# A change to a kernel

A Trainium2 kernel in raw Bass. Each change is traced through the code before it is run; then its result is given, and at the end why.

## The inputs

From the reference program:

~~~python
D_MODEL = 2048
BATCH = 1
SEQ = 256
DEPTH = 1
HEAD_DIM = 128
N_HEADS = D_MODEL // HEAD_DIM
MIX_W = N_HEADS * HEAD_DIM
A_HEADS = 3 * N_HEADS // 8
C_HEADS = N_HEADS // 4
B_HEADS = N_HEADS - A_HEADS - C_HEADS
A_W = A_HEADS * HEAD_DIM
B_W = B_HEADS * HEAD_DIM
C_W = C_HEADS * HEAD_DIM
DIL_PATTERNS = ((128, 1), (512, 4), (2048, 16))
BAND_BLK = 128
NSA_KV = 2
NSA_GROUP = B_HEADS // NSA_KV
KV_W = NSA_KV * HEAD_DIM
CMP_LEN = 32
CMP_STRIDE = 16
SLC_LEN = 64
SLC_TOPN = 8
NSA_WINDOW = 512
FORCE = 1e4
MOBA_BLK = 256
MOBA_TOPK = 3
GATHER_QBLK = 16
REL_BUCKETS = 32
REL_MAX_DIST = 1024
PEER_HEADS = 8
PEER_NKEYS = 128
PEER_EXPERTS = PEER_NKEYS * PEER_NKEYS
PEER_DQ = 256
PEER_TOPK = 16
PEER_TOKBLK = 128
PLE_DIM = 256
EPS = 1e-6
PROJ_SPLITS = (A_W, A_W, A_W, B_W, KV_W, KV_W, KV_W, KV_W, KV_W, KV_W, 3 * B_HEADS, C_W, C_W, C_W)
PROJ_COLS = sum(PROJ_SPLITS)
PROJ_BOUNDS = tuple(int(c) for c in np.cumsum(PROJ_SPLITS)[:-1])
_drawn_inputs = setup_inputs
def setup_inputs(seed: int = 0) -> dict:
    key = jax.random.key(seed)
    k = jax.random.split(key, 20)
    f32 = jnp.float32
    def nrm(kk, shape, scale):
        return jax.random.normal(kk, shape, f32) * scale
    return {
        'x': nrm(k[0], (BATCH, SEQ, D_MODEL), 1.0),
        'p': nrm(k[1], (DEPTH, BATCH, SEQ, PLE_DIM), 1.0),
        'ln_mix': 1.0 + nrm(k[2], (DEPTH, D_MODEL), 0.02),
        'w_in': nrm(k[3], (DEPTH, D_MODEL, PROJ_COLS), D_MODEL ** -0.5),
        'cmp_wk': nrm(k[4], (DEPTH, CMP_LEN, HEAD_DIM, HEAD_DIM), (CMP_LEN * HEAD_DIM) ** -0.5),
        'cmp_wv': nrm(k[5], (DEPTH, CMP_LEN, HEAD_DIM, HEAD_DIM), (CMP_LEN * HEAD_DIM) ** -0.5),
        'cmp_pos': nrm(k[6], (DEPTH, CMP_LEN, HEAD_DIM), 0.1),
        'out_norm': 1.0 + nrm(k[7], (DEPTH, MIX_W), 0.02),
        'w_out': nrm(k[8], (DEPTH, MIX_W, D_MODEL), MIX_W ** -0.5),
        'rel_bias': nrm(k[9], (REL_BUCKETS, N_HEADS), 0.5),
        'ln_ffn': 1.0 + nrm(k[10], (DEPTH, D_MODEL), 0.02),
        'peer_wq': nrm(k[11], (DEPTH, D_MODEL, PEER_HEADS * PEER_DQ), D_MODEL ** -0.5),
        'peer_keys': nrm(k[12], (DEPTH, PEER_HEADS, 2, PEER_NKEYS, PEER_DQ // 2), (PEER_DQ // 2) ** -0.5),
        'peer_u': nrm(k[13], (DEPTH, PEER_EXPERTS, D_MODEL), D_MODEL ** -0.5),
        'peer_v': nrm(k[14], (DEPTH, PEER_EXPERTS, D_MODEL), PEER_HEADS ** -0.5),
        'ln_ple': 1.0 + nrm(k[15], (DEPTH, D_MODEL), 0.02),
        'ple_gate': nrm(k[16], (DEPTH, D_MODEL, D_MODEL), D_MODEL ** -0.5),
        'ple_proj': nrm(k[17], (DEPTH, PLE_DIM, D_MODEL), PLE_DIM ** -0.5),
        'ln_final': 1.0 + nrm(k[18], (D_MODEL,), 0.02),
    }
def setup_inputs(seed=0):
    import zlib
    import numpy as np
    out = dict(_drawn_inputs(seed))
    spreads = {}
    factors = {'out_norm': 2.83, 'ln_ffn': 8.617, 'ln_ple': 64.0, 'ln_final': 8.126}
    for name, (base, spread) in spreads.items():
        noise = np.random.default_rng([zlib.crc32(name.encode()), seed]).standard_normal(out[name].shape)
        drawn = base * np.exp(spread * noise) if base else spread * noise
        out[name] = __import__('jax').numpy.asarray(drawn.astype(out[name].dtype))
    for name, factor in factors.items():
        out[name] = (out[name] * factor).astype(out[name].dtype)
    return out
~~~

## The kernel

This version passes the check below. Parts that the changes do not touch are left out, as marked.

~~~python
import math
import numpy as np
import concourse.bass as bass
from concourse import mybir
SEQ, D, HD = 256, 2048, 128
P = 128
TT = SEQ // P
KT = D // P
A_H, B_H, C_H, KV = 6, 6, 4, 2
NH = A_H + B_H + C_H
GROUP = B_H // KV
GATES = 3 * B_H
# ... lines 13 to 15 left out
PEER_H, NKEYS, TOPK = 8, 128, 16
# ... lines 17 to 31 left out
IN_ORDER = [KC // 2, VC // 2, *range(QB // 2, KC // 2), KS // 2, VS // 2, KW // 2, VW // 2,
            *[(u + 2 * n) // 2 for n in range(A_H // 2) for u in (QA, KA, VA)],
            QC // 2, KCC // 2, QC // 2 + 1, KCC // 2 + 1, VCC // 2, VCC // 2 + 1]
AT_GROUP = {g: n for n, g in enumerate(IN_ORDER)}
# ... lines 36 to 40 left out
RING = 4
GRING = 8
SLOTS = PEER_H * TOPK
VBLK = 3
# ... lines 45 to 53 stand in the diff
    dist = 255 - np.arange(RLEN)
    d = np.maximum(dist, 0)
    exact = BUCKETS // 2
# ... lines 57 to 63 left out
    count = (dist <= 128).astype(int) + (dist % 4 == 0) + (dist % 16 == 0)
    dilated = np.where((dist >= 0) & (count > 0), np.log(np.maximum(count, 1)), NEG)
# ... lines 66 to 68 left out
def calls():
    out = []
    for h in range(B_H):
        g = h // GROUP
        out.append((QB + h, KS + g, VS + g, A_H + h, A_H + h, "full", 3 * h + 1, True, False))
        out.append((QB + h, KW + g, VW + g, A_H + h, A_H + h, "full", 3 * h + 2, False, False))
        out.append((QB + h, g, g, A_H + h, A_H + h, "cmp", 3 * h, False, True))
    for h in range(A_H):
        out.append((QA + h, KA + h, VA + h, h, h, "full", None, True, True))
    for h in range(C_H):
        out.append((QC + h, KCC + h, VCC + h, A_H + B_H + h, A_H + B_H + h, "full", None, True, True))
    return out
class Steps:
    def __init__(self, eng, sem):
        self.eng, self.sem, self.n, self.base = eng, sem, 0, 0
# ... lines 84 to 88 left out
    def wait_apart(self):
        self.wait()
        self.eng.nop(nofuse=True)
    def enter(self, turn, per_turn):
        self.before, self.per_turn = self.n, per_turn
        self.base, self.n = self.before + turn * per_turn, 0
    def leave(self, turns):
        assert self.n == self.per_turn, (self.n, self.per_turn)
        self.base, self.n = 0, self.before + turns * self.per_turn
def build(nc, x, p, ln_mix, w_in, cmp_wk, cmp_wv, cmp_pos, out_norm, w_out, rel_bias, ln_ffn, peer_wq,
          peer_keys, peer_u, ln_ple, ple_gate, ple_proj, ln_final, table, xt, gmix_in, v_gathered, v_dense, out):
# ... lines 100 to 103 left out
    def at(name, offset, shape, dt=fp32):
        return nc.alloc_sbuf_tensor_at(name, shape, dt, offset=base + offset)
    def placer(start):
        cursor = [start]
        def place(name, shape, dt=fp32):
            o = cursor[0]
            cursor[0] += -(-int(np.prod(shape[1:])) * size[dt] // 32) * 32
            return at(name, o, shape, dt)
        return place, cursor
    KB = 1024
    hres = at("hres", 0, [P, TT, D])
# ... lines 115 to 140 left out
    keyst = at("keyst", 190 * KB, [P, 2 * PEER_H, NKEYS])
    scores = at("scores", 168 * KB, [P, TT * PEER_H, 2, NKEYS])
    keys = at("keys", 176 * KB, [P, 2 * PEER_H, HD])
    pproj = [at(f"pproj{k}", (160, 32)[k] * KB, [P, D]) for k in range(PLE // P)]
    pp_keep = at("pp_keep", 16 * KB, [P, TT, D])
    pp_made = at("pp_made", 56 * KB, [P, TT, D])
    ptile = at("ptile", 40 * KB, [P, TT, PLE])
    ptt = at("ptt", 42 * KB, [P, PLE // P, SEQ])
    spread = at("spread", 32 * KB, [P, TT, NKEYS, P])
    rows = [at(f"rows{r}", (96 + 8 * r) * KB, [P, D]) for r in range(GRING)]
# ... lines 151 to 169 stand in the diff
    place, cursor = placer(172 * KB)
    wg = place("wg", [P, KT, GATES])
    wghi = place("wghi", [P, KT, GATES], f32r)
# ... lines 173 to 175 left out
    assert cursor[0] <= 184 * KB
    place, cursor = placer(188 * KB)
# ... lines 178 to 183 left out
    assert cursor[0] <= 200 * KB, cursor[0]
    place, cursor = placer(184 * KB)
    s1 = place("s1", [P, 2, NKEYS])
    s2 = place("s2", [P, 2, NKEYS])
    cand = place("cand", [P, TOPK, TOPK])
    cand2 = place("cand2", [P, TOPK, TOPK])
    pick = place("pick", [P, 2, TOPK, TOPK])
    assert cursor[0] <= 190 * KB
    place, cursor = placer(200 * KB)
    ident = place("ident", [P, P])
    ones = place("ones", [P, P])
# ... lines 195 to 201 stand in the diff
    topf = place("topf", [P, 2, TOPK])
    best = place("best", [P, TOPK])
    bestj = place("bestj", [P, TOPK], u32)
    bidx = place("bidx", [P, 2, TOPK], u32)
    bidxf = place("bidxf", [P, 2, TOPK])
# ... lines 207 to 216 left out
    picked = place("picked", [P, 2, TOPK])
    nbest = place("nbest", [P, 1])
    iota = place("iota", [P, NKEYS])
    expert = [place(f"expert{b}", [P, TOPK], i32) for b in range(2)]
    gsum = [place(f"gsum{b}", [P, 1]) for b in range(2)]
    gexp = [place(f"gexp{b}", [P, TOPK]) for b in range(2)]
    dots = [place(f"dots{b}", [P, TOPK]) for b in range(2)]
    gel = [place(f"gel{b}", [P, TOPK]) for b in range(2)]
# ... lines 225 to 227 left out
    vidx = [place(f"vidx{r}", [P, TT, VBODY // 2], i32) for r in range(2)]
    assert base + cursor[0] <= nc.sbuf_usable_end, (base + cursor[0], nc.sbuf_usable_end)
# ... lines 230 to 233 left out
    iotap = bank[2][:, 0:NKEYS]
# ... lines 235 to 238 left out
    ppdram = nc.dram_tensor("p_projected", (P, TT, D), fp32, kind="Internal").ap()
    def sem(name):
        return nc.alloc_semaphore(name)
# ... lines 242 to 264 left out
    TURNS_BEFORE = {s: sum(NG[t] // 2 for t in stages[:n]) for n, s in enumerate(stages)}
# ... lines 266 to 280 left out
    fetched = [sem(f"rows_fetched{r}") for r in range(GRING)]
    eaten = sem("rows_used")
    gelu_ready = sem("gelu_ready")
    tsl_mm, tsl_sb = [[sem(f"{n}{t}") for t in range(TT)] for n in ("slots_transposed", "slots_copied")]
    hot_dist, hot_unit = sem("hot_distances"), sem("hot_units")
# ... lines 286 to 292 stand in the diff
    U_FETCHES = PEER_H * TT * TOPK // GRING
    coef_ready, pp_out, pp_in, p_in = sem("coef_ready"), sem("pp_out"), sem("pp_in"), sem("p_in")
    pt2_mm, pt2_sb, pp_mm, pp_sb = sem("p_transposed"), sem("p_copied"), sem("pp_mm"), sem("pp_sb")
    ple_added, out_sem = sem("ple_added"), sem("out_written")
# ... lines 297 to 303 stand in the diff
    CMP_PARTS = 4
    CALL_AT = {2 * AT_GROUP[VW // 2] + 2 + c: c for c in range(3 * B_H + A_H)}
    CALL_AT |= {2 * AT_GROUP[KCC // 2 + 1] + 1 + n: 3 * B_H + A_H + n for n in range(C_H)}
# ... lines 307 to 313 left out
    for c, call in enumerate(CALLS):
        if call[7]:
            HEAD_ORD[call[4]] = len(HEAD_ORD)
    LAST = {c: call[4] for c, call in enumerate(CALLS) if call[8]}
# ... lines 318 to 322 left out
    PEER_STEPS = TT * PEER_H
    PAIRS = PEER_STEPS // 2
    HALF = PAIRS // TT
# ... lines 326 to 332 stand in the diff
        return chunk_tile[:, :, :].rearrange("p (a b) c -> p a (b c)", b=2)
    def group_sum(stage, g):
        n, h = divmod(g, 2)
# ... lines 336 to 344 left out
    with block:
        @block.sync
        def _(sp):
# ... lines 348 to 350 left out
            def stream(stage, ngroups, after=None, between=None):
# ... lines 352 to 354 left out
                def turn(i, peeled, narrow=False):
                    for r in range(RING):
                        if not peeled:
                            sp.wait_ge(lo_ready[stage], i * RING + r - RING + 1)
                        elif after:
                            sp.wait_ge(lo_ready[after], 2 * NG[after] - RING + r + 1)
                        col = (2 * i + r // 2) * CHUNK_C
                        if stage == "gate" and not peeled:
                            sp.nop(nofuse=True)
                        if narrow:
                            sp.dma_start(raw[r][:, :, :], view[:, r % 2, :, bass.ds(col, CHUNK_C)])\
                                .then_inc(landed[r], 16)
                        else:
                            sp.dma_start(wide(raw[r]), wide_view[:, r, :, bass.ds(2 * i * CHUNK_C, 2 * CHUNK_C)])\
                                .then_inc(landed[r], 16)
                turn(0, True)
                if between:
                    between()
                if stage == "gate":
                    sp.wait_ge(clo_ready, NKEYS)
                    sp.wait_ge(pp_out, 16)
                    sp.dma_start(pp[:, :, :], ppdram).then_inc(pp_in, 16)
                for i in range(1, ngroups // 2):
                    turn(i, False, narrow=i >= WIDE_TURNS)
            for n in range(IN_CHUNKS):
                g, half, r = IN_ORDER[n // 2], n % 2, n % RING
# ... lines 381 to 383 left out
                rows_ = slice(half * CHUNK_K * P, (half + 1) * CHUNK_K * P)
# ... lines 385 to 389 left out
                if n in CMP_LOAD_AT:
                    kv, part = divmod(CMP_LOAD_AT.index(n), 2)
# ... lines 392 to 396 left out
            def x_once_more():
                sp.wait_ge(s_pv, NC_)
                for tt in range(TT):
                    sp.dma_start(hres[:, tt, :], x[0, tt * P:(tt + 1) * P, :]).then_inc(x_in, 16)
            stream("out", NG["out"], after="in", between=x_once_more)
# ... lines 402 to 419 left out
                    .then_inc(wq_landed[slot], 16)
            sp.wait_ge(norm_done["ffn"], 1 + 4 * TT)
            sp.wait_ge(mm_done["wq"], RING * NG["wq"])
# ... lines 423 to 445 stand in the diff
                for tt in range(TT):
                    cols = slice(half * D // 2, (half + 1) * D // 2)
                    sp.wait_ge(fin_done[half], (tt + 1) * (half + 1))
# ... lines 449 to 451 left out
        def _(pool):
# ... lines 453 to 455 left out
            pool.iota(iota[:, :], [[1, NKEYS]], base=0, channel_multiplier=0,
# ... lines 457 to 467 left out
            for n, g in enumerate((ln_ffn, ln_ple)):
# ... lines 469 to 479 left out
            for kv, unit in ((0, KC), (1, VC)):
                for g in range(KV):
                    a = pr[:, unit + g, :]
                    win = bass.AP(tensor=a.tensor, offset=a.offset, ap=[a.ap[0], [1, CMP_LEN], [CMP_STRIDE, NCMP]])
# ... lines 484 to 489 left out
            tile1 = bass.AP(tensor=rdram.tensor, offset=P - 1, ap=[shift, heads, [1, SEQ]])
            tile0 = bass.AP(tensor=rdram.tensor, offset=SEQ - 1, ap=[shift, heads, [1, P]])
# ... lines 492 to 521 left out
            def look_up():
                ps.did(pool.tensor_tensor(pick[:, :, :, :], pick[:, :, :, :],
                                          topf[:, :, None, :].broadcast_to([P, 2, TOPK, TOPK]), ALU.mult))
                ps.wait_apart()
            def name_experts(s, b):
                slots = bass.ds(s * TOPK, TOPK)
# ... lines 528 to 533 left out
                ps.did(pool.tensor_scalar(bidxf[:, 0, :], picked[:, 0, :], float(NKEYS), None, ALU.mult))
# ... lines 535 to 542 left out
            def fetch(pairs, peeled, last=False, ring=rows):
                for b in range(2):
                    s = pairs * 2 + b
                    if not peeled and b == 0:
                        pool.nop(nofuse=True)
                    for k in range(TOPK):
                        slot = k % GRING
                        if not (peeled and b == 0 and k < GRING):
                            pool.wait_ge(eaten, s * TOPK + k - GRING + 1)
                        pool.nop(nofuse=True)
                        dst = ring[slot]
                        pool.indirect_dma_start(dst[:, :], None, peer_u[0],
                                                bass.IndirectOffsetOnAxis(ap=expert[b][:, k:k + 1], axis=0))\
                            .then_inc(fetched[slot], 16)
# ... lines 557 to 568 left out
            with pool.Fori(2, PAIRS - 1) as i:
                ps.enter(i - 2, 2 * PICK_STEPS)
                fetch(i, False)
# ... lines 572 to 597 stand in the diff
                pool.wait_ge(hot2_ready, 2 * q + 1)
                pool.nop(nofuse=True)
                pool.tensor_tensor(hot2[1][m][:, :, :], hot2[1][m][:, :, :],
                                   tsl[1][:, 2, bass.ds(TOKB * q, TOKB)][:, :, None].broadcast_to([P, TOKB, NKEYS]),
# ... lines 602 to 604 left out
                weigh_hots(0, m)
            with pool.Fori(1, SPREADS // 4) as i:
                for m in range(4):
# ... lines 608 to 620 stand in the diff
            for g in range(NG["gate"] - 1):
                pool.wait_ge(ple_added, g + 1)
                cols = slice(g * CHUNK_C, (g + 1) * CHUNK_C)
                pool.tensor_tensor(xn[:, :, cols], hres[:, :, cols],
                                   gain[:, None, cols].broadcast_to([P, TT, CHUNK_C]), ALU.mult).then_inc(gained, 1)
        @block.scalar
        def _(act):
            def take_hi(c):
                act.wait_ge(norm_done["mix"], c + 1)
                act.copy(xthi[:, c * XK:(c + 1) * XK, :], xnt[:, c * XK:(c + 1) * XK, :]).then_inc(tr_hi["mix"], 1)
            def split_hi(stage, turn, r, peeled):
                act.wait_ge(landed[r], 16 * (TURNS_BEFORE[stage] + turn + 1))
                if not (peeled and r < 2):
                    act.wait_ge(mm_done[stage], RING * turn + r - 1)
                act.copy(whi[r % 2][:, :, :], raw[r][:, :, :]).then_inc(hi_ready[stage], 1)
            def run(stage, take, presplit=0, beside_first=None, beside=None, after_splits=None):
                def turn(i, peeled, last=False):
                    if not peeled or presplit < 1:
                        split_hi(stage, i, 0, peeled)
                    if not peeled and take:
                        take(2 * i - 1, 1)
                    if not peeled or presplit < 2:
                        split_hi(stage, i, 1, peeled)
                    if peeled and beside_first:
# ... lines 645 to 647 left out
                    split_hi(stage, i, 2, peeled)
                    if take:
                        take(2 * i, 0)
                    split_hi(stage, i, 3, peeled)
                turns = NG[stage] // 2
                turn(0, True)
                with act.Fori(1, turns - 1) as i:
                    turn(i, False)
                turn(turns - 1, False, last=True)
# ... lines 657 to 672 left out
            def gate_weights_hi():
                act.wait_ge(wg_in, 16)
                act.copy(wghi[:, :, :], wg[:, :, :]).then_inc(gate_hi, 1)
# ... lines 676 to 695 left out
            def copy_pt(c):
# ... lines 697 to 700 left out
                act.copy(pts[c % 2][0:rows_, 0:w], bank[4][0:rows_, 0:w]).then_inc(s_pts, 1)
            def head_out(c):
                h = LAST[c]
                act.wait_ge(s_pv, c + 1)
                act.copy(pr[:, Q_UNIT[h], :], bank[6 + HEAD_ORD[h] % 2][:, 0:SEQ]).then_inc(s_ot, 1)
# ... lines 706 to 714 left out
            def y_high(n):
# ... lines 716 to 718 left out
                act.copy(xthi[:, a:b, :], heads(n, Q_UNIT)).then_inc(y_hi, 1)
# ... lines 720 to 781 left out
            def take_queries(g):
# ... lines 783 to 785 left out
                act.copy(qt[:, g % 4, :, :], bank[g % 2][:, :].rearrange("p (u t) -> p u t", u=2)).then_inc(evac["wq"], 1)
# ... lines 787 to 803 left out
            def copy_x(tt):
                act.copy(xps[tt][:, :], xn[:, tt, :]).then_inc(x_copied, 1)
# ... lines 806 to 809 left out
            def gelu(turn, b):
                act.wait_ge(eaten, (2 * turn + b + 1) * TOPK)
# ... lines 812 to 846 left out
            for k in range(PLE // P):
                act.wait_ge(pt2_mm, k + 1)
                act.copy(ptt[:, k, :], bank[2 + k][:, 0:SEQ]).then_inc(pt2_sb, 1)
            for n in range(8):
                act.wait_ge(pp_mm, n + 1)
                tt, cb = n // 4, n % 4
                act.copy(pp_made[:, tt, cb * 512:(cb + 1) * 512], bank[n % 2][:, :]).then_inc(pp_sb, 1)
            gelu(1, 1)
            act.wait_ge(pp_sb, 8)
# ... lines 856 to 858 left out
            for tt in range(TT):
                act.copy(pp_keep[:, tt, :], pp_made[:, tt, :]).then_inc(pp_sb, 1)
# ... lines 861 to 864 left out
            def tile0_hots(q, m, peeled):
# ... lines 866 to 868 left out
                for c in range(2):
                    for a in range(TOKB):
                        act.activation(h[c][:, a, :], iota[:, :], ACT.Abs, scale=-1.0,
                                       bias=tsl[0][:, c, bass.ds(TOKB * q + a, 1)]).then_inc(hot_dist, 1)
# ... lines 873 to 878 left out
                for a in range(TOKB):
                    act.activation(h[1][:, a, :], h[1][:, a, :], ACT.Copy,
                                   scale=tsl[0][:, 2, bass.ds(TOKB * q + a, 1)]).then_inc(hot_ready, 1)
            def peer(i, spreading, last, first=False):
                for b in range(2):
# ... lines 884 to 887 left out
                    if spreading:
                        q = (2 * (i - HALF) + b) * PER_STEP
                        for m in range(PER_STEP):
                            tile0_hots(q + m, m, first and b == 0)
# ... lines 892 to 895 left out
            with act.Fori(2, HALF) as i:
                peer(i, False, False)
            act.wait_ge(tsl_mm[0], 1)
            act.copy(tsl[0][:, :, :], bank[5][:, 0:3 * P].rearrange("p (a t) -> p a t", a=3)).then_inc(tsl_sb[0], 1)
            act.wait_ge(pp_sb, 8 + TT)
            act.wait_ge(tsl_sb[0], 1)
            peer(HALF, True, False, first=True)
            with act.Fori(HALF + 1, PAIRS - 1) as i:
# ... lines 904 to 906 left out
            act.copy(tsl[1][:, :, :], bank[5][:, 0:3 * P].rearrange("p (a t) -> p a t", a=3)).then_inc(tsl_sb[1], 1)
            with act.Fori(0, SPREADS // 4) as i:
# ... lines 909 to 911 left out
            def v_halves(i, r, peeled=False):
                c = VBODY * i + r
                if peeled and r == 0:
                    act.wait_ge(pp_out, 16)
                if not (peeled and r < 2):
# ... lines 917 to 931 stand in the diff
            act.wait_ge(small_sb, 3)
            for n, blk in enumerate(T_BLOCKS):
                for j in range(2):
# ... lines 935 to 939 left out
            act.wait_ge(v_used, TT * SLOTS)
            act.wait_ge(sums_added, TT * VBLK)
            for tt in range(TT):
                act.activation(squares[:, tt, :], hres[:, tt, :], ACT.Square, accum_out=ssq[:, tt:tt + 1])\
# ... lines 944 to 947 left out
            def group_squares(group):
                cols = bass.ds(group * CHUNK_C, CHUNK_C)
                for tt in range(TT):
                    act.activation(squares[:, tt, cols], hres[:, tt, cols], ACT.Square,
                                   accum_out=ssqs[:, tt, bass.ds(group, 1)]).then_inc(ple_sq, 1)
            def sigmoid_out(group, parity):
                act.wait_ge(mm_done["gate"], products_for(group))
                first = isinstance(group, int) and group == 0
                if not first:
# ... lines 957 to 961 left out
                if not first:
# ... lines 963 to 980 left out
        def _(dve):
# ... lines 982 to 1202 left out
            def split_pairs(s):
                st.wait()
                dve.tensor_scalar(bidx[:, 0, :], bestj[:, :], 4, None, ALU.logical_shift_right).then_inc(chosen, 1)
                dve.tensor_scalar(bidx[:, 1, :], bestj[:, :], TOPK - 1, None, ALU.bitwise_and).then_inc(chosen, 1)
            ROUTE_STEPS = 2 + 2 + 3 + 1 + 3 + 1
            def tile1_hots(i, m, peeled):
# ... lines 1209 to 1211 left out
                for c, hot in ((1, hot2[1][m]), (0, hot1[1][m])):
                    dve.tensor_tensor(hot[:, :, :], iotap[:, None, :].broadcast_to([P, TOKB, NKEYS]),
                                      tsl[1][:, c, bass.ds(TOKB * q, TOKB)][:, :, None]
                                      .broadcast_to([P, TOKB, NKEYS]), ALU.is_equal).then_inc(hot2_ready, 1)
# ... lines 1216 to 1223 left out
            def peer_step(turn, b, tt, first=False, last=False, ring=rows):
                s = 2 * turn + b
                for k in range(TOPK):
                    dve.wait_ge(fetched[k % GRING], (s * (TOPK // GRING) + k // GRING + 1) * 16)
                    r = ring[k % GRING]
                    dve.scalar_tensor_tensor(out=r[:, :], in0=r[:, :], scalar=1.0, in1=xps[tt][:, :], op0=ALU.mult,
                                             op1=ALU.mult, accum_out=dots[b][:, k:k + 1]).then_inc(eaten, 1)
# ... lines 1231 to 1289 left out
            peer_step(0, 0, 0, first=True, ring=early_rows)
# ... lines 1291 to 1293 left out
            with dve.Fori(2, HALF) as i:
# ... lines 1295 to 1299 left out
            with dve.Fori(HALF, PAIRS - 1) as i:
# ... lines 1301 to 1306 left out
            coefficients(PEER_STEPS - 1, 1)
            dve.wait_ge(eaten, PEER_STEPS * TOPK)
# ... lines 1309 to 1313 left out
            with dve.Fori(1, SPREADS // 4) as i:
                for m in range(4):
                    tile1_hots(i, m, False)
# ... lines 1317 to 1326 stand in the diff
                c = VBODY * i + r
                dve.wait_ge(chi_ready, c + 1)
                if not (peeled and r < 2):
                    dve.wait_ge(v_hi_mm, c - 1)
                dve.tensor_tensor(clo[r % 2][:, :, :], spread[:, :, bass.ds(c, 1), :].rearrange("p a o t -> p a (o t)"),
# ... lines 1332 to 1338 stand in the diff
                v_lows(0, r, True)
# ... lines 1340 to 1345 stand in the diff
                    cols = hres[:, tt, VGATH + v_blocks[b].start:VGATH + v_blocks[b].stop]
                    dve.tensor_tensor(cols, cols, bank[tt * VBLK + VBLK - 1 - b][:, 0:VCOLS[b]], ALU.add)\
                        .then_inc(sums_added, 1)
            dve.wait_ge(small_sb, 3)
            for n, blk in enumerate(T_BLOCKS):
# ... lines 1351 to 1362 left out
            def add_ple(group, parity):
                dve.wait_ge(evac["gate"], TT * group + TT)
                cols = bass.ds(group * CHUNK_C, CHUNK_C)
# ... lines 1366 to 1368 left out
                dve.tensor_tensor(hres[:, :, cols], hres[:, :, cols], g, ALU.add).then_inc(ple_added, 1)
# ... lines 1370 to 1404 left out
        def _(pe):
            def wide_chunk(stage, i, r):
# ... lines 1407 to 1412 left out
                for k in range(CHUNK_K // 2):
                    kk = r * CHUNK_K // 2 + k
                    for u in range(TT):
                        cols = slice(u * P, (u + 1) * P)
                        dst = bank[WIDE_BANKS[stage][i % 2][u]][:, :]
# ... lines 1418 to 1422 left out
            def chunk(stage, i, r):
# ... lines 1424 to 1427 left out
                for k in range(CHUNK_K):
                    kk = r % 2 * CHUNK_K + k
                    for u in range(2):
# ... lines 1431 to 1434 left out
                        dst = acc[:, u * SEQ:(u + 1) * SEQ]
# ... lines 1436 to 1456 left out
            def in_chunk(j):
                n, half = j // 2, j % 2
# ... lines 1459 to 1536 left out
            def score(c):
# ... lines 1538 to 1540 left out
                dst = bank[2 + c % 2]
# ... lines 1542 to 1553 left out
            def transpose_probs(c):
# ... lines 1555 to 1558 left out
                dst, pr_ = bank[4], pb[c % 3]
# ... lines 1560 to 1566 left out
            def values(c):
                _, _, v, _, h, kind, _, first, final = CALLS[c]
# ... lines 1569 to 1576 left out
                dst, pt = bank[6 + n % 2], pts[c % 2]
# ... lines 1578 to 1689 left out
            for n in range(8):
                tt, cb = n // 4, n % 4
                if n >= 2:
                    pe.wait_ge(pp_sb, n - 1)
# ... lines 1694 to 1697 left out
            def transpose_slots(tt):
                pe.wait_ge(coef_ready, (tt + 1) * PEER_H)
                cols = slice(tt * SLOTS, (tt + 1) * SLOTS)
                for a, src in enumerate((slot_idx[:, 0, cols], slot_idx[:, 1, cols], slot_coef[:, cols])):
                    last = pe.transpose(bank[5][:, a * P:(a + 1) * P], src, ident[:, :])
                last.then_inc(tsl_mm[tt], 1)
            def spread_group(tt, i, m, peeled):
# ... lines 1705 to 1710 left out
                if not peeled:
# ... lines 1712 to 1716 left out
            for tt in range(TT):
# ... lines 1718 to 1720 left out
                with pe.Fori(1, SPREADS // HOTS[tt]) as i:
# ... lines 1722 to 1725 left out
            def v_products(i, r, first=False):
                c = VBODY * i + r
                pe.wait_ge(vhi_ready, c + 1)
                for x in (chi[r % 2], clo[r % 2]):
                    if x is clo[r % 2]:
                        pe.wait_ge(clo_ready, c + 1)
                    for tt in range(TT):
                        for b in range(VBLK):
                            dst, cols = v_block(tt, b)
                            last = pe.matmul(dst, x[:, tt, :], vhi[r % 2][:, cols], start=first and x is chi[0],
                                             stop=False, skip_group_check=True)
                last.then_inc(v_hi_mm, 1)
                pe.wait_ge(vlo_ready, c + 1)
# ... lines 1739 to 1763 stand in the diff
            for n, blk in enumerate(T_BLOCKS):
                if n == 0:
                    pe.wait_ge(v_used, TT * SLOTS)
# ... lines 1767 to 1770 left out
                for j in range(2):
                    for u in range(2):
                        k = 4 * blk + 2 * j + u
                        for tt in range(TT):
                            last = pe.transpose(bank[T_BANKS[n % 2][j]][:, u * SEQ + tt * P:u * SEQ + (tt + 1) * P],
                                                hres[:, tt, k * P:(k + 1) * P], ident[:, :])
# ... lines 1777 to 1786 left out
def kernel(**inputs):
# ... lines 1788 to 1791 left out
    for name in NAMES:
        a = np.ascontiguousarray(inputs[name])
        arrays[f"{name}_dram"] = a
        args.append(nc.dram_tensor(f"{name}_dram", a.shape, mybir.dt.from_np(a.dtype), kind="ExternalInput").ap())
    arrays["table_dram"] = bias_table()
# ... lines 1797 to 1804 stand in the diff
    args.append(nc.dram_tensor("out_dram", (1, SEQ, D), mybir.dt.float32, kind="ExternalOutput").ap())
    build(nc, *args)
    r = run(nc, [arrays], core_ids=[0])
    return r.results[0]["out_dram"]
~~~

## The check

Each version is built for the chip and then run in the instruction-level simulator with its race detector on. The run must end, and the outputs must be finite and agree with the reference within bounds. A version can fail by a data race, a semaphore race, a deadlock, NaN or inf, wrong values, a read of memory that it has not written, or a refusal by the build. The simulator fills memory that was never written with NaN and refuses most reads of bytes that still belong to an earlier tile.

## Change 1, to the kernel above

~~~diff
--- before.py
+++ after.py
@@ -45,9 +45,9 @@
 VGATH = 672
 VDENSE = D - VGATH
 VCOLS = [460, 458, 458]
-VRING = 4
-VROWS = 8
-VBODY = 8
+VPAIRS = 3
+VBODY = 2 * VPAIRS
+VROWS0, VROWS = 4, 6
 TOKB = 4
 RLEN = 384
 def bias_table():
@@ -151,19 +151,23 @@
     early_rows = rows[:5] + [at(f"early_rows{r}", (72 + 8 * (r - 5)) * KB, [P, D]) for r in range(5, GRING)]
     HOTS = [2, 4]
     o_spread = [190 * KB, 160 * KB]
-    tsl = [at("tsl0", 198 * KB, [P, 3, P]), at("tsl1", 201 * KB, [P, 3, P])]
+    tsl = [at(f"tsl{t}", 198 * KB, [P, 3, P]) for t in range(TT)]
     hot1 = [[at(f"hot1_{t}_{b}", o_spread[t] + 2 * b * KB, [P, TOKB, NKEYS]) for b in range(HOTS[t])]
             for t in range(TT)]
     hot2 = [[at(f"hot2_{t}_{b}", o_spread[t] + 2 * (HOTS[t] + b) * KB, [P, TOKB, NKEYS]) for b in range(HOTS[t])]
             for t in range(TT)]
-    vraw = [at(f"vraw{r}", 176 * KB + 4 * VDENSE * r, [P, VDENSE]) for r in range(VRING)]
-    vlo = [at(f"vlo{r}", 176 * KB + 4 * VDENSE * r, [P, VDENSE], f32r) for r in range(VRING)]
+    o_pair = [176 * KB, 176 * KB + 8 * VDENSE, 16 * KB]
+    vpair = [at(f"vpair{b}", o_pair[b], [P, 2 * VDENSE]) for b in range(VPAIRS)]
+    vraw = [vpair[r // 2][:, r % 2 * VDENSE:(r % 2 + 1) * VDENSE] for r in range(VBODY)]
+    vlo = [at(f"vlo{r}", o_pair[r // 2] + r % 2 * 4 * VDENSE, [P, VDENSE], f32r) for r in range(VBODY)]
     vhi = [at(f"vhi{b}", 160 * KB + 4 * VDENSE * b, [P, VDENSE], f32r) for b in range(2)]
-    vrow = [at(f"vrow{r}", 16 * KB + 4 * VGATH * r, [P, VGATH]) for r in range(5)]
-    vrow += [at(f"vrow{r}", 160 * KB + 8 * VDENSE + 4 * VGATH * (r - 5), [P, VGATH]) for r in (5, 6)]
-    chi = [at(f"chi{b}", 16 * KB + 20 * VGATH + b * KB, [P, TT, P], f32r) for b in range(2)]
-    clo = [at(f"clo{b}", 176 * KB + 4 * VRING * VDENSE + b * KB, [P, TT, P], f32r) for b in range(2)]
-    assert 8 * VDENSE + 8 * VGATH <= 16 * KB and 4 * VRING * VDENSE + 2 * KB <= 24 * KB and 20 * VGATH + 2 * KB <= 16 * KB
+    chi = [at(f"chi{b}", 16 * KB + 8 * VDENSE + b * KB, [P, TT, P], f32r) for b in range(2)]
+    clo = [at(f"clo{b}", 176 * KB + 16 * VDENSE + b * KB, [P, TT, P], f32r) for b in range(2)]
+    vrow = [at("vrow0", 18 * KB + 8 * VDENSE, [P, VGATH]), None]
+    vrow += [at(f"vrow{2 + n}", 160 * KB + 8 * VDENSE + 4 * VGATH * n, [P, VGATH]) for n in range(2)]
+    vrow += [at(f"vrow{4 + t}", (32 + 64 * t) * KB, [P, VGATH]) for t in range(TT)]
+    assert 8 * VDENSE + 8 * VGATH <= 16 * KB and 16 * VDENSE + 2 * KB <= 24 * KB
+    assert 8 * VDENSE + 2 * KB + 4 * VGATH <= 16 * KB and VGATH <= VBODY * P
     pp = at("pp", 136 * KB, [P, TT, D])
     squares = at("squares", 160 * KB, [P, TT, D])
     sig = [at(f"sig{b}", (152 + 2 * b) * KB, [P, TT * CHUNK_C]) for b in range(2)]
@@ -195,7 +199,7 @@
     posn = at("posn", 200 * KB + 1024, [CMP_LEN, HD])
     ongn = at("ongn", 200 * KB + 1536, [NH, HD])
     gainn = at("gainn", 200 * KB + 2048, [2 * KT, HD])
-    vrow.append(at("vrow_last", cursor[0], [P, VGATH]))
+    vrow[1] = at("vrow1", cursor[0], [P, VGATH])
     slot_idx = place("slot_idx", [P, 2, TT * SLOTS])
     top = place("top", [P, 2, TOPK])
     topi = place("topi", [P, 2, TOPK], u32)
@@ -286,7 +290,7 @@
     hot_ready, weighted = sem("tile0_one_hots"), sem("tile1_weighted_one_hots")
     hot2_ready = sem("tile1_one_hots")
     spread_mm, spread_sb = [[sem(f"{n}{t}") for t in range(TT)] for n in ("spread_products", "spread_copied")]
-    v_landed = [sem(f"v_landed{r}") for r in range(VRING)]
+    v_landed = [sem(f"v_pair_landed{b}") for b in range(VPAIRS)]
     chi_ready, clo_ready, vhi_ready, vlo_ready = sem("chi_ready"), sem("clo_ready"), sem("vhi_ready"), sem("vlo_ready")
     v_hi_mm, v_lo_mm = sem("v_hi_products"), sem("v_lo_products")
     vidx_ready, v_used = sem("vidx_ready"), sem("v_rows_used")
@@ -297,7 +301,7 @@
     fin_root, v_final, sums_added = sem("final_root"), sem("v_last_products"), sem("v_sums_added")
     ple_sq, gained, fin_done = sem("ple_squares"), sem("gain_applied"), [sem(f"final_half{h}") for h in range(2)]
     T_BLOCKS = (0, 1, 2, 3)
-    FIRST_OVER_HOTS = (5, 6, 7)
+    FIRST_OVER_HOTS = (2, 3)
     T_BANKS = [(6, 7), (2, 5)]
     CALLS = calls()
     NC_ = len(CALLS)
@@ -326,7 +330,7 @@
     SPREADS = P // TOKB
     PER_STEP = SPREADS // PEER_H
     PICK_AT = 13
-    V_TURNS = NKEYS // VBODY
+    V_TURNS, V_TAIL = divmod(NKEYS, VBODY)
     WIDE_TURNS = 3
     WIDE_BANKS = {"out": [(0, 1), (4, 5)], "gate": [(0, 1), (3, 4)]}
     def wide(chunk_tile):
@@ -423,23 +427,23 @@
             sp.dma_start(ptile[:, :, :], p[0, 0].rearrange("(t q) c -> q t c", q=P)).then_inc(p_in, 16)
             sp.wait_ge(routed, PEER_STEPS)
             sp.wait_ge(spread_sb[0], SPREADS)
-            vview = v_dense.rearrange("(c q) d -> q c d", q=P)
-            def v_load(c, r):
-                sp.dma_start(vraw[r % VRING][:, :], vview[:, bass.ds(c, 1), :]
-                             .rearrange("q o d -> q (o d)")).then_inc(v_landed[r % VRING], 16)
-            for c in range(VBODY):
-                if c >= VRING:
-                    sp.wait_ge(v_lo_mm, c - VRING + 1)
-                v_load(c, c)
-                if c == VRING - 1:
-                    sp.wait_ge(pp_sb, 8 + TT)
-                    sp.wait_ge(eaten, PEER_STEPS * TOPK)
-                    sp.dma_start(ppdram, pp_keep[:, :, :]).then_inc(pp_out, 16)
+            def v_load(n, b):
+                sp.dma_start(vpair[b][:, :], v_dense[bass.ds(n, 1), :, :].rearrange("o q d -> q (o d)"))\
+                    .then_inc(v_landed[b], 16)
+            v_load(0, 0)
+            v_load(1, 1)
+            sp.wait_ge(pp_sb, 8 + TT)
+            sp.wait_ge(eaten, PEER_STEPS * TOPK)
+            sp.dma_start(ppdram, pp_keep[:, :, :]).then_inc(pp_out, 16)
+            sp.wait_ge(pp_out, 16)
+            v_load(2, 2)
             with sp.Fori(1, V_TURNS) as i:
-                for r in range(VBODY):
-                    sp.wait_ge(v_lo_mm, VBODY * i + r - VRING + 1)
-                    v_load(VBODY * i + r, r)
-            sp.wait_ge(clo_ready, NKEYS - VRING)
+                for b in range(VPAIRS):
+                    sp.wait_ge(v_lo_mm, VBODY * i + 2 * b + 2 - VBODY)
+                    v_load(VPAIRS * i + b, b)
+            sp.wait_ge(v_lo_mm, VBODY * V_TURNS + 2 - VBODY)
+            v_load(VPAIRS * V_TURNS, 0)
+            sp.wait_ge(clo_ready, NKEYS - 4)
             stream("gate", NG["gate"])
             sp.dma_start(gain[:, :], ln_final[None, :].partition_broadcast(P)).then_inc(gain_in, 16)
             for half in range(2):
@@ -572,26 +576,32 @@
             ps.leave(PAIRS - 3)
             fetch(PAIRS - 1, False, last=True)
             by_tile = slot_row[:, :].rearrange("p (t s) -> p t s", t=TT)
-            def v_index(i, half):
-                pool.tensor_copy(vidx[half][:, :, :], by_tile[:, :, bass.ds(VBODY * i + half * VBODY // 2, VBODY // 2)])\
+            def v_index(i, half, count=VBODY // 2):
+                pool.tensor_copy(vidx[half][:, :, 0:count], by_tile[:, :, bass.ds(VBODY * i + half * VBODY // 2, count)])\
                     .then_inc(vidx_ready, 1)
-            def v_fetch(i, half, first=False, last=False):
-                idx, count = vidx[half], VBODY // 2
-                c0 = VBODY * i + half * count
+            def v_fetch(turn, i, half, count=VBODY // 2, after=VBODY // 2):
                 pool.wait_ge(vidx_ready, 2 * i + half + 1)
                 pool.nop(nofuse=True)
                 for j in range(TT * count):
-                    if first and j in FIRST_OVER_HOTS:
+                    n = TT * half * VBODY // 2 + j
+                    b = n % (VROWS0 if turn == 0 else VROWS)
+                    if turn == 0 and n in FIRST_OVER_HOTS:
                         pool.wait_ge(hot2_ready, 2 * SPREADS)
                         pool.wait_ge(spread_sb[1], SPREADS)
-                    if not first and j % TT == 0:
-                        pool.wait_ge(v_used, TT * c0 + j + TT - VROWS)
-                        pool.nop(nofuse=True)
-                    pool.indirect_dma_start(vrow[j][:, :], None, v_gathered,
-                                            bass.IndirectOffsetOnAxis(ap=idx[:, j % TT, j // TT:j // TT + 1], axis=0))\
-                        .then_inc(fetched[j], 16)
-                    if j == VROWS - TT and not (last and half == 1):
-                        v_index(i + half, 1 - half)
+                    if turn == 0 and n >= VROWS0:
+                        pool.wait_ge(v_used, n - VROWS0 + 1)
+                    elif turn == 1 and n < VROWS0:
+                        pool.wait_ge(v_used, TT * VBODY - VROWS0 + n + 1)
+                    elif turn == 1 and n < VROWS:
+                        pool.wait_ge(clo_ready, VBODY)
+                    elif turn >= 1:
+                        pool.wait_ge(v_used, TT * VBODY * i + n - VROWS + 1)
+                    pool.nop(nofuse=True)
+                    pool.indirect_dma_start(vrow[b][:, :], None, v_gathered,
+                                            bass.IndirectOffsetOnAxis(ap=vidx[half][:, j % TT, j // TT:j // TT + 1], axis=0))\
+                        .then_inc(fetched[b], 16)
+                    if j == TT * count - TT and after:
+                        v_index(i + half, 1 - half, after)
             pool.wait_ge(eaten, PEER_STEPS * TOPK)
             def weigh_hots(i, m):
                 q = 4 * i + m
@@ -608,13 +618,15 @@
                     weigh_hots(i, m)
             v_index(0, 0)
             pool.wait_ge(pp_out, 16)
-            v_fetch(0, 0, first=True)
-            v_fetch(0, 1)
-            with pool.Fori(1, V_TURNS - 1) as i:
-                v_fetch(i, 0)
-                v_fetch(i, 1)
-            v_fetch(V_TURNS - 1, 0, last=True)
-            v_fetch(V_TURNS - 1, 1, last=True)
+            for turn in range(2):
+                v_fetch(turn, turn, 0)
+                v_fetch(turn, turn, 1)
+            with pool.Fori(2, V_TURNS - 1) as i:
+                v_fetch(2, i, 0)
+                v_fetch(2, i, 1)
+            v_fetch(2, V_TURNS - 1, 0)
+            v_fetch(2, V_TURNS - 1, 1, after=V_TAIL)
+            v_fetch(2, V_TURNS, 0, count=V_TAIL, after=0)
             pool.wait_ge(clo_ready, NKEYS)
             split_first_lo("gate")
             pool.wait_ge(gain_in, 48)
@@ -917,15 +929,18 @@
                     act.wait_ge(v_lo_mm, c - 1)
                 act.copy(chi[r % 2][:, :, :], spread[:, :, bass.ds(c, 1), :].rearrange("p a o t -> p a (o t)"))\
                     .then_inc(chi_ready, 1)
-                act.wait_ge(v_landed[r % VRING], 16 * (VBODY // VRING * i + r // VRING + 1))
+                if r % 2 == 0:
+                    act.wait_ge(v_landed[r // 2], 16 * (i + 1))
                 if not (peeled and r < 2):
                     act.wait_ge(v_hi_mm, c - 1)
-                act.copy(vhi[r % 2][:, :], vraw[r % VRING][:, :]).then_inc(vhi_ready, 1)
+                act.copy(vhi[r % 2][:, :], vraw[r]).then_inc(vhi_ready, 1)
             for r in range(VBODY):
                 v_halves(0, r, True)
             with act.Fori(1, V_TURNS) as i:
                 for r in range(VBODY):
                     v_halves(i, r)
+            for r in range(V_TAIL):
+                v_halves(V_TURNS, r)
             act.wait_ge(clo_ready, NKEYS)
             for r in range(2):
                 split_hi("gate", 0, r, True)
@@ -1317,10 +1332,16 @@
             dve.wait_ge(spread_sb[1], SPREADS)
             def use_v_row(i, r, tt, peeled):
                 n = TT * r + tt
-                dve.wait_ge(fetched[n % VROWS], 16 * (U_FETCHES + TT * VBODY // VROWS * i + n // VROWS + 1))
+                if peeled:
+                    b = n % VROWS0
+                    dve.wait_ge(fetched[b], 16 * (U_FETCHES + n // VROWS0 + 1))
+                else:
+                    b = n % VROWS
+                    uses = TT * VBODY // VROWS0 if b < VROWS0 else 0
+                    dve.wait_ge(fetched[b], 16 * (U_FETCHES + uses + TT * VBODY // VROWS * (i - 1) + n // VROWS + 1))
                 if not (peeled and r == 0):
                     dve.wait_ge(v_used, TT * VBODY * i + n - TT + 1)
-                dve.scalar_tensor_tensor(out=hres[:, tt, 0:VGATH], in0=vrow[n % VROWS][:, :],
+                dve.scalar_tensor_tensor(out=hres[:, tt, 0:VGATH], in0=vrow[b][:, :],
                                          scalar=slot_coef[:, bass.ds(VBODY * i + r + tt * SLOTS, 1)],
                                          in1=hres[:, tt, 0:VGATH], op0=ALU.mult, op1=ALU.add).then_inc(v_used, 1)
             def v_lows(i, r, peeled=False):
@@ -1332,7 +1353,7 @@
                                   chi[r % 2][:, :, :].bitcast(fp32), ALU.subtract).then_inc(clo_ready, 1)
                 use_v_row(i, r, 0, peeled)
                 dve.wait_ge(vhi_ready, c + 1)
-                dve.tensor_tensor(vlo[r % VRING][:, :], vraw[r % VRING][:, :], vhi[r % 2][:, :].bitcast(fp32),
+                dve.tensor_tensor(vlo[r][:, :], vraw[r], vhi[r % 2][:, :].bitcast(fp32),
                                   ALU.subtract).then_inc(vlo_ready, 1)
                 use_v_row(i, r, 1, peeled)
             for r in range(VBODY):
@@ -1340,6 +1361,8 @@
             with dve.Fori(1, V_TURNS) as i:
                 for r in range(VBODY):
                     v_lows(i, r)
+            for r in range(V_TAIL):
+                v_lows(V_TURNS, r)
             for b in range(VBLK):
                 for tt in range(TT):
                     dve.wait_ge(v_final, TT * b + tt + 1)
@@ -1739,25 +1762,25 @@
                 for tt in range(TT):
                     for b in range(VBLK):
                         dst, cols = v_block(tt, b)
-                        last = pe.matmul(dst, chi[r % 2][:, tt, :], vlo[r % VRING][:, cols], start=False, stop=False,
+                        last = pe.matmul(dst, chi[r % 2][:, tt, :], vlo[r][:, cols], start=False, stop=False,
                                          skip_group_check=True)
                 last.then_inc(v_lo_mm, 1)
             pe.wait_ge(spread_sb[1], SPREADS)
             for r in range(VBODY):
                 v_products(0, r, first=r == 0)
-            with pe.Fori(1, V_TURNS - 1) as i:
+            with pe.Fori(1, V_TURNS) as i:
                 for r in range(VBODY):
                     v_products(i, r)
-            for r in range(VBODY - 1):
-                v_products(V_TURNS - 1, r)
+            for r in range(V_TAIL - 1):
+                v_products(V_TURNS, r)
             pe.wait_ge(vhi_ready, NKEYS)
             pe.wait_ge(clo_ready, NKEYS)
             pe.wait_ge(vlo_ready, NKEYS)
-            r = VBODY - 1
+            r = V_TAIL - 1
             for b in range(VBLK):
                 for tt in range(TT):
                     dst, cols = v_block(tt, b)
-                    for n, (x, v) in enumerate(((chi, vhi[r % 2]), (clo, vhi[r % 2]), (chi, vlo[r % VRING]))):
+                    for n, (x, v) in enumerate(((chi, vhi[r % 2]), (clo, vhi[r % 2]), (chi, vlo[r]))):
                         last = pe.matmul(dst, x[r % 2][:, tt, :], v[:, cols], start=False, stop=n == 2,
                                          skip_group_check=True)
                     last.then_inc(v_final, 1)
@@ -1797,8 +1820,9 @@
     args.append(nc.dram_tensor("table_dram", arrays["table_dram"].shape, mybir.dt.float32, kind="ExternalInput").ap())
     xt = inputs["x"][0].T.reshape(KT, P, SEQ).transpose(1, 0, 2)
     v = inputs["peer_v"][0]
+    v_pairs = v[:, VGATH:].reshape(NKEYS // 2, 2, P, VDENSE).transpose(0, 2, 1, 3).reshape(NKEYS // 2, P, 2 * VDENSE)
     for name, a in (("xt", xt), ("ln_mix_by_partition", inputs["ln_mix"].reshape(KT, P).T),
-                    ("peer_v_gathered", v[:, :VGATH]), ("peer_v_dense", v[:, VGATH:])):
+                    ("peer_v_gathered", v[:, :VGATH]), ("peer_v_dense", v_pairs)):
         arrays[f"{name}_dram"] = np.ascontiguousarray(a)
         args.append(nc.dram_tensor(f"{name}_dram", arrays[f"{name}_dram"].shape, mybir.dt.float32,
                                    kind="ExternalInput").ap())
~~~

### Trace

1. The hunks in order.
- Constants: VRING goes, VPAIRS=3, VBODY=6, VROWS0=4, VROWS=6.
- Buffers: `tsl[1]` moves from 201 KB to 198 KB. There are three `vpair` buffers, `vraw` are views by r and `vlo` tensors by r on the same bytes, `chi` and `vrow` move, and `vrow[4]`/`vrow[5]` lie at 32 and 96 KB.
- `vrow[1]` takes the old `vrow_last` bytes.
- `v_landed` has one semaphore per pair.
- FIRST_OVER_HOTS is (2, 3).
- V_TURNS, V_TAIL = 21, 2.
- SP loads pairs.
- Pool: new `v_index`/`v_fetch` counts, and waits on `v_used`, `clo_ready`, `vidx_ready`.
- ACT, DVE and PE get tails. DVE has new `fetched` targets.
- The host repacks `peer_v_dense`.

2. Bytes. 4*VDENSE=5504 and 4*VGATH=2688. `vpair0` is 176K+0..11008 and `vpair1` is 176K+11008..22016. `clo` is 176K+22016..24064, below 24576. `vpair2` is 16K+0..11008, `chi` runs to 13056 and `vrow0` to 15744, below 16384. `vrow2/3` end at 160K+11008+5376=176K exactly. These fit.

3. Does `tsl[1]` at 198 KB (176K+22528..24064) collide with `tsl[0]` or `clo`? The printed readers of `tsl[0]` are ACT's own activations; PE's tile 0 products wait for them on `hot_ready`, and ACT's copy waits for `tsl_mm[1]`, which PE raises after those products. `clo` is written after `dve.wait_ge(spread_sb[1], SPREADS)`, when all tile 1 hots have been built, weighed and used. `vpair1` stops 512 bytes below 198 KB. Closed.

4. Does `vrow[1]` overwrite live routing data, now that slot 1 is outside FIRST_OVER_HOTS? It shares bytes with `slot_idx` and the small routing tiles. Pool issues it after `weigh_hots`, whose input `tsl[1]` follows `tsl_mm[1]`, which follows `pe.wait_ge(coef_ready, (tt + 1) * PEER_H)` and the transposes reading `slot_idx`. That chain covers the PE reads. The old `tsl[1]` at 201 KB would have been a hazard beside it, but it has moved.

5. Pair loads. `v_load(2, 2)` overlays `pp_keep` and follows `sp.wait_ge(pp_out, 16)`. For i=1, b=0, 1, 2 the waits are v_lo_mm 2, 4, 6, just the chunks held before. At i=20, b=2 it is 120: chunks 118 and 119 are done. The tail waits for 122 and loads pair 63 in buffer 0. ACT waits 16*(i+1) once per pair, up to 352 at i=21. Each buffer has one load in flight, so no count is ambiguous. The odd member follows the same wait on ACT.

6. Host layout. `reshape(64,2,128,1376).transpose(0,2,1,3)` gives [pair, q, member, d]. `vraw[r]` slices member r%2, so chunk c gets rows 128c+q. DRAM shape (64,128,2752) matches `v_dense[bass.ds(n, 1), :, :]`.

7. ACT, DVE and PE counts. Chunks are 6+20*6+2=128. Parity r%2 equals c%2 because VBODY is even. PE runs the full body for i=1..20, then r=0 of the tail (c=126), and r=1 (c=127) in the final form with `v_final`. `vhi` reuse waits `v_hi_mm` c-1. Closed.

8. Row `fetched` targets. U_FETCHES is 8*2*16/8=32. In turn 0, slots 0..3 are used three times: n=11, slot 3, waits 16*35. In turn 1, n=0 waits 16*36 on slot 0, while n=4 waits 16*33 on slot 4. In turn 20, n=11, slot 5 waits 16*(32+38+2)=16*72. The tail's n=3 waits 16*(32+3+40+1)=16*76. Each equals the number issued.

9. Row reuse. Turn 0, n=4 waits v_used 1 and n=11 waits 8. Turn 1, n=0 waits 9 because the slot last held row 8. Turn 1, n=6 waits 13. Turn 2, n=0 waits 19, for row 18. The tail's n=0 waits 247, for row 246. Exact throughout, and no cycle appears: DVE can consume each row before Pool needs its slot.

10. `vrow[4]`/`vrow[5]` cover spread columns 0..5 of each tile (2688 of 3072 bytes). Pool waits `clo_ready` 6, and DVE's sixth `clo` follows ACT's sixth `chi`, so both readers are done. At the end the gate stream starts at `clo_ready` 124, before the last rows are used. Whether `raw` touches 32 or 96 KB stands in left-out lines, so this stays undecided.

11. Index buffers. `v_index(i + half, 1 - half, after)` overwrites the other `vidx` after j=4 is issued. Are all fetches that take their indices from it finished?
- Turn 0, half 1: n=10 waits v_used 7, and half 0 had rows 0..5. Safe.
- Turn 1, half 0: n=3 already waited v_used 12. Safe.
- Turn 1, half 1: n=10 waits 12+10-6+1=17, so rows 0..16 are used. `vidx[0]` served rows 12..17. Row 17, which takes `vidx[0][:, 1, 2:3]`, is not covered. The wait for 18 comes at j=5, after the `tensor_copy` into `vidx[0]`.
- Turn 2, half 0: n=4 waits 24+4-6+1=23, but `vidx[1]` served rows 18..23, and 24 is needed. The same recurs in each Fori half.

12. Could the old code have had the same gap? With eight rows, at j=6 it waited `TT * c0 + 6 + 2 - 8`, that is TT*c0: every row of the previous half. The new wait gives TT*c0-1.

13. Does something else order row 17's fetch before the copy? Its completion goes to `fetched[5]`, waited on only by DVE, and DVE's next `v_used` increment is the eighteenth. `clo_ready` is not waited on there. Issue order on Pool remains. The Trainium skill (DMA page) says the ordering a kernel author has is the completion semaphore, and that Pool's Q7 cores build the descriptors. If an index counts as read only when descriptors are built at issue, the overwrite is harmless; the Trainium skill does not say when the index operand is released.

14. `vidx_ready`: one initial plus two for each of 21 turns gives 43, and the tail waits 2*21+0+1=43. The tail index takes columns 126..127. Closed.

15. Weighing. Row, pair and product counts all close. The first fault met is likely the missing edge of step 11: a Pool write of `vidx[0]` against row 17's indirect DMA, in turn 1 on every schedule if index reads belong to the DMA. Second is the unseen place of `raw` against `vrow[4]`/`vrow[5]`. Both would be data races. The forecast is a data race, with substantial doubt because index reads may end at issue.

Verdict before the run: it fails with a data race (chance of passing: 48 in 100).

### Result

The version failed with a data race.

~~~text
RaceCondition: Single-core race (core 0)
WRITE(vidx0_212) without proper synchronization with prior op READ(vidx0_212) that updates rows_fetched5 to 528, but this WRITE only waited on rows_fetched5 >= 512.
Prior Instruction I-1806 :  PL DMACopy out=[dt.float32@vrow5_148_set:[[672, 128], [1, 672]]] in=[dt.float32@peer_v_gathered_dram_set:[[672, 16384], [1, 672]], dt.int32@vidx0_212_set+5:[[6, 128], [1, 1]], R[Pool_last_index_1804]] queue=qPoolDynamic mode=Copy oob_is_err=True cce_op=AluOpType.bypass single_packet=False ant_dge_precooked=False  update:S[rows_fetched5]+=16
Current Instruction I-1834 :  PL TensorCopy out=[dt.int32@vidx0_212_set:[[6, 128], [1, 6]]] in=[dt.int32@slot_row_183_set+12:[[256, 128], [128, 2], [1, 3]]]  update:S[vidx_ready]++1
~~~

## Trying a fix

Step 11 found this: row 17's DMA reads `vidx0` at +5 and lifts `rows_fetched5` to 528, while the copy from `slot_row` +12 has only 512 behind it. The repair must put that copy after a wait for `v_used` 18, which j=5 already makes.

~~~diff
--- before.py
+++ after.py
@@ -601,5 +601,5 @@
                                             bass.IndirectOffsetOnAxis(ap=vidx[half][:, j % TT, j // TT:j // TT + 1], axis=0))\
                         .then_inc(fetched[b], 16)
-                    if j == TT * count - TT and after:
+                    if j == TT * count - 1 and after:
                         v_index(i + half, 1 - half, after)
             pool.wait_ge(eaten, PEER_STEPS * TOPK)
~~~

From turn 1, half 1 the copy follows n=11's wait for 12i+6, and from turn 2, half 0 it follows n=5's wait for 12i: every row of the previous half. Turn 1, half 0 already has `v_used` 12; turn 0, half 1 has 8 against 6. No wait or count is added, and `vidx_ready` is waited on only by Pool itself, in the next `v_fetch`, which already stood behind the same `v_used` wait, so no new deadlock. The remaining risk is step 10: `raw` may overlie `vrow[4]` or `vrow[5]` before rows 250 and 251 are used. Chance of passing: 69 in 100.

The patched version passed the check.

The pass confirms that a copy placed after the wait at `j` = 5 satisfies the checker, and that step 10's doubt raised nothing in this run; the patched version was not run on a chip. The patch cures the fault with a completion edge and adds no wait. The copy now stands behind one more gather's wait and issue. The one line serves every half, the tail's index included, so no other printed place needs mending.

## Why change 1 failed

The run's message shows the checker's rule: the gather's read of its index lasts until the DMA's completion increment is observed, so a Pool write of that buffer needs a wait that proves this completion. Pool can learn it through `v_used`, because DVE raises that count for a row after its own wait on the row's `fetched` semaphore.

Before the change, the wait that step 12 recounts gave this proof: it was made once per pair of rows and counted both. The change waits once per row, with `+ 1` where `+ TT` stood, so the wait at `j` = 4 leaves out the previous half's last row, and the copy still followed the first gather of the last pair.

Harm on a chip is unclear. A pair of Q7 cores builds the descriptors, and consecutive Pool instructions are no barrier between cores.

The trace in hindsight. The forecast before the first run was right. Step 11 decided it and holds: it named the very pair in the message. Step 12 holds too: it found the old protection. The result settles step 13's doubt for the checker: issue order on Pool does not end the index read. It leaves the chip open. Step 10's doubt about `raw` over `vrow[4]`/`vrow[5]` rested on left-out lines. The patched version keeps that placement, and the checker raised nothing there. The recurrence in later halves follows from the arithmetic, but the message reports the first pair alone.

To carry over. When a ring of gathered rows, its turn length or the waits on its slots change, recount what has been waited for before each rewrite of an index buffer: it must prove that every gather using that buffer completed, not only the one holding the slot being reused.
